# A change to a kernel

A Trainium2 kernel in raw Bass. Each change is traced through the code before it is run; then its result is given, and at the end why.

## The inputs

From the reference program:

~~~python
D_MODEL = 1024
BATCH = 1
SEQ = 512
DEPTH = 1
HEAD_DIM = 128
MIX_WIDTH = D_MODEL
GDN_WIDTH = MIX_WIDTH // 2
RET_WIDTH = MIX_WIDTH - GDN_WIDTH
GDN_HEADS = GDN_WIDTH // HEAD_DIM
RET_HEADS = RET_WIDTH // HEAD_DIM
SHORT_CONV = 4
FFN_CONV = 3
D_FF = ((8 * D_MODEL // 3 + 255) // 256) * 256
CHUNK = 64
RET_ROPE_BASE = 10000.0
EPS = 1e-6
IN_SPLITS = (GDN_WIDTH, GDN_WIDTH, GDN_WIDTH, GDN_WIDTH, GDN_HEADS, GDN_HEADS,
             RET_WIDTH, RET_WIDTH, RET_WIDTH, RET_WIDTH)
IN_COLS = 4 * GDN_WIDTH + 2 * GDN_HEADS + 4 * RET_WIDTH
DEPTH_2 = 2
N_ATTN_HEADS = 8
HEAD_DIM_2 = D_MODEL // 16
ATTN_DIM = N_ATTN_HEADS * HEAD_DIM_2
Q_BLOCK = 128
FORGET_BIAS_MEAN = 3.0
POOL_WINDOWS = (2, 4, 8, 16)
N_POOL_GROUPS = len(POOL_WINDOWS)
POOL_GROUP_DIM = D_MODEL // 8
POOL_DIM = N_POOL_GROUPS * POOL_GROUP_DIM
EVEN_IN_DIM = 3 * ATTN_DIM + N_ATTN_HEADS + POOL_DIM
EVEN_MIX_DIM = ATTN_DIM + POOL_DIM
CONV_DIM = D_MODEL
CONV_WIDTH = 31
D_FF_2 = 2816
def setup_inputs(seed=0):
    out = dict(first_inputs(seed))
    for name, value in second_inputs(seed + 1).items():
        if name != "x":
            out[name + "_2"] = value
    return out
def setup_inputs(seed=0):
    import zlib
    import numpy as np
    out = dict(_drawn_inputs(seed))
    spreads = {}
    factors = {'gdn_norm_w': 5.494,
     'mlp_norm_w': 3.598,
     'even_q_norm_g_2': 5.637,
     'even_k_norm_g_2': 4.501,
     'odd_dw_b_2': 3.266,
     'odd_ln_b_2': 6.625,
     'ffn_conv_b_2': 3.185}
    for name, (base, spread) in spreads.items():
        noise = np.random.default_rng([zlib.crc32(name.encode()), seed]).standard_normal(out[name].shape)
        drawn = base * np.exp(spread * noise) if base else spread * noise
        out[name] = __import__('jax').numpy.asarray(drawn.astype(out[name].dtype))
    for name, factor in factors.items():
        out[name] = (out[name] * factor).astype(out[name].dtype)
    return out
~~~

## The kernel

This version passes the check below. Parts that the changes do not touch are left out, as marked.

~~~python
from collections import namedtuple
from contextlib import ExitStack
import numpy as np
import concourse.bass as bass
from concourse import mybir
F32 = mybir.dt.float32
F32R = mybir.dt.float32r
ALU = mybir.AluOpType
ACT = mybir.ActivationFunctionType
AX = mybir.AxisListType.X
P = 128
S = 512
D = 1024
DK = D // P
TB = S // P
F_FF = 2816
FC = F_FF // P
HEADS = 4
AH, AD = 8, 64
TAPS_GDN, TAPS_FF, TAPS_DW = 4, 3, 31
# ... lines 21 to 36 left out
COLS = dict(attn_norm=DK, mlp_norm=DK, final_norm=DK, even_norm=DK, odd_norm=DK, ffn_norm0=DK, ffn_norm1=DK,
            ln_g=DK, ln_b=DK, dw_b=DK, pool_scale=len(WINDOWS), gdn_norm=1, q_norm=1, k_norm=1,
            a_log=1, ab_bias=1, b_f=1, gdn_conv=12 * TAPS_GDN, mlp_conv=2 * FC * TAPS_FF,
            ffn_conv0=2 * FC * TAPS_FF, ffn_conv1=2 * FC * TAPS_FF, ffn_bias0=2 * FC, ffn_bias1=2 * FC,
            dw=DK * TAPS_DW)
COL_AT, _at = {}, 0
for _n, _w in COLS.items():
    COL_AT[_n] = _at
    _at += _w
NCOLS = _at
DOWN = (("a", 8), ("b", 8), ("c", 6))
def feed_order(f):
    return [(f"{f}_up", i, BLK) for i in range(2 * FC)] + \
           [(f"{f}_down_{n}", m, w * P) for m in range(DK) for n, w in DOWN]
PIECES = [("w_in", i, BLK) for i in range(32)] + \
         [("out_ret", i, S) for i in range(DK)] + \
         [("out_gdn", i, S) for i in range(DK)] + feed_order("ff_a") + \
         [("even_in", i, BLK) for i in range(16)] + [("out_pool", i, S) for i in range(DK)] + \
         [("out_att", i, S) for i in range(DK)] + feed_order("ff_b") + \
         [("pw1", i, BLK) for i in range(2 * DK)] + [("pw2", i, BLK) for i in range(DK)] + feed_order("ff_c")
EVEN_BLOCKS = (("k", 0), ("q", 0), ("u", 0), ("k", 1), ("q", 1), ("u", 1), ("u", 2), ("k", 2), ("q", 2), ("u", 3), ("k", 3), ("q", 3))
FILL = EVEN_BLOCKS[3:] + (("out", 0), ("out", 1), ("out", 2), None, ("out", 3), ("out", 4), ("out", 5), ("out", 6), ("out", 7))
SLOTTED = len(FILL)
HALVED = FILL.index(None)
STEPS = HEADS * TB
NORMED = {1: 2, 2: 3, 5: 4, 6: 5, 8: 6, 9: 7}
FORGOTTEN = {0: 2, 3: 3, 5: 4, 7: 5, 10: 6, 11: 7}
LATE = {2: 0, 4: 1, 6: 2, 8: 3}
POOLS = {0: 0, 3: 1, 5: 2, 7: 3}
NPIECES = len(PIECES)
PIECE_AT = {(_n, _i): _at for _at, (_n, _i, _w) in enumerate(PIECES)}
NORMS = ("attn_norm", "mlp_norm", "even_norm", "ffn_norm0", "odd_norm", "ffn_norm1")
class Counts:
    def __init__(self):
        self.made, self.met, self.newest = {}, {}, None
    def give(self, sem):
        self.made[sem] = self.made.get(sem, 0) + 1
        self.newest = sem
        return sem
    def own(self, sem):
        return self.made[sem]
    def latest(self):
        return self.newest, self.made[self.newest]
    def due(self, sem, k=1):
        self.met[sem] = self.met.get(sem, 0) + k
        return self.met[sem]
def names(**members):
    return namedtuple("Names", members)(**members)
def packs(ch):
    return WHOLE if ch == DK - 1 else PACKED
GROUPS = 32 + 2 * DK + (2 * FC + DK) + 16 + 2 * DK + (2 * FC + DK) + 3 * DK + (2 * FC + DK)
CONV_AT = GROUPS - (2 * FC + DK) - 3 * DK
ROOT_COUNT = {0: 1, 1: 2, 3: 5, 4: 6, 5: 7}
SMALL = 2 * P
COMMON = 3 * DK * S + RAWS * BLK + 2 * RING * BLK + NCOLS + SMALL + 4 * S + DK + TB + 1
ARENA = 212800 // 4 - COMMON - 24
SEMS = """cols_ready cols_rest consts_ready mix_ready mask_ready decay_ready even_ready out_stored
 hi_ready lo_ready block_done evac eps_ready vec_step act_step
 nh_ready sq_ready nl_ready acc_done stat_done root_done root_stored rcol_ready wfe_ready
 sqb_ready accb_done second_sum
 tap_done conv_done silu_done glu_done ah_ready al_ready
# ... lines 98 to 104 stand in the diff
 f_for_act f_logged f_rows att_squared att_summed att_logged att_root att_scaled
 mixed_ready pooled pool_hi pool_low forget_ready scores_done scored powers weights_ready turned turned_ready
 att_done att_hi att_low
 sigmoid_done first_tap taps_done taps_used pivot_done pivot_ready
 u_chunks u_square u_squared ln_sums ln_done delta_ready variance rstd_ready ln_scaled ln_silu ln_hi ln_low""".split()
def allocate(nc, ctx):
    def sb(name, shape, dt=F32):
        return ctx.enter_context(nc.sbuf_tensor(name, shape, dt))
    consts = sb("consts", [P, SMALL])
    return names(
        res=sb("res", [P, DK, S]), nh=sb("nh", [P, DK, S], F32R), nl=sb("nl", [P, DK, S], F32R),
        raw=sb("raw", [P, RAWS, BLK]), wh=sb("wh", [P, RING, BLK], F32R), wl=sb("wl", [P, RING, BLK], F32R),
        cols=sb("cols", [P, NCOLS]), consts=consts, ones=consts[:, 0:P], ident=consts[:, P:2 * P],
        acc=sb("acc", [P, S]), r=sb("r", [P, S]), sq=sb("sq", [P, 2, S]), wfe=sb("wfe", [P, DK]), rcol=sb("rcol", [P, TB]),
        eps=sb("eps", [P, 1]),
        bank=[ctx.enter_context(nc.psum_tensor(f"bank{i}", [P, S], F32)) for i in range(8)],
        raw_ready=[ctx.enter_context(nc.semaphore(f"raw_ready{i}")) for i in range(RAWS)],
        packed=[ctx.enter_context(nc.semaphore(f"packed{i}")) for i in range(KEPT)],
        shifted=[ctx.enter_context(nc.semaphore(f"shifted{i}")) for i in range(KEPT)],
        row_ready=[ctx.enter_context(nc.semaphore(f"row_ready{i}")) for i in range(2)],
        x_ready=[ctx.enter_context(nc.semaphore(f"x_ready{i}")) for i in range(DK)],
        **{s: ctx.enter_context(nc.semaphore(s)) for s in SEMS})
def col(c, name, k=0, parts=P):
    at = COL_AT[name] + k
    return c.cols[0:parts, at:at + 1]
def odd_blocks(t, lv):
    return t.rearrange("p (b two w) -> p b two w", two=2, w=1 << lv)[:, :, 1, :]
def heads32(t):
    return t.rearrange("p (h n) -> p h n", n=Q)
def heads_view(t):
    return t.rearrange("p (h n) -> p h n", h=HEADS)
def tap_bank(ch):
    return 4 + ch % 2 if ch < DK - 2 else ch - (DK - 2)
def tensor_program(c, m1, ff, m2, cf, e):
    n = Counts()
    bank = c.bank
    held = {}
    at = dict(piece=0, group=0)
    def mm(out, lhsT, rhs, start, stop):
        return e.matmul(out, lhsT, rhs, start=start, stop=stop, skip_group_check=True)
    def split_product(out, wh, wl, xh, xl, start, stop):
        mm(out, wh, xh, start, False)
        mm(out, wh, xl, False, False)
        return mm(out, wl, xh, False, stop)
    def take(j):
        if j in held:
            e.wait_ge(c.evac, held[j] + 1)
        held[j] = at["group"]
        at["group"] += 1
    def vacate(j):
        if j in held:
            e.wait_ge(c.evac, held[j] + 1)
            del held[j]
    def piece(j, xh, xl, ks, first=True, last=True, ready=None, base=0):
        g = at["piece"]
        at["piece"] += 1
        e.wait_ge(c.lo_ready, g + 1)
        for i, k in enumerate(ks):
            if ready is not None:
                e.wait_ge(ready, base + k + 1)
            done = split_product(bank[j][:, :], c.wh[:, g % RING, i * P:(i + 1) * P], c.wl[:, g % RING, i * P:(i + 1) * P],
                                 xh[:, k, :], xl[:, k, :], first and i == 0, last and i == len(ks) - 1)
# ... lines 167 to 194 left out
    def token_pieces(ready=None, base=0, between=None, fn=None):
        for w in range(RING):
# ... lines 197 to 201 left out
            for t in range(TB):
                if w == 0:
                    take(t)
                for k in (2 * w, 2 * w + 1):
                    ts, ws = slice(t * P, (t + 1) * P), slice((k % 2) * S, (k % 2 + 1) * S)
# ... lines 207 to 215 left out
    def feed_forward(i):
# ... lines 217 to 223 left out
        for m in range(DK):
# ... lines 225 to 227 left out
            for p, (_, w) in enumerate(DOWN):
                piece(j, ff.yh, ff.yl, range(k0, k0 + w), first=p == 0, last=p == len(DOWN) - 1,
# ... lines 230 to 233 left out
        piece(j, yh, yl, range(HEADS), ready=ready, base=base)
# ... lines 235 to 242 left out
            token_sums(0)
        if s == 5:
            e.wait_ge(c.mix_ready, 16 * 2)
            e.wait_ge(c.gate_scaled, 1)
            mm(bank[4][0:64, :], m1.gate_sums, m1.ln, True, True).then_inc(n.give(c.gate_summed), 1)
    token_pieces()
    steps = [(h, j) for h in range(HEADS) for j in range(TB)]
    def ret_scores(s):
        h, j = steps[s]
        if s >= 2:
            e.wait_ge(c.ret_weighed, s - 1)
        mm(bank[2 + s % 2][:, 0:S - j * P], m1.rk[:, h, j * P:(j + 1) * P], m1.rq[:, h, j * P:S],
           True, True).then_inc(n.give(c.ret_scored), 1)
    def ret_output(s):
        h, j = steps[s]
        e.wait_ge(c.ret_weighed, s + 1)
        if j == 0 and h >= 2:
            e.wait_ge(c.ret_copied, h - 1)
        mm(bank[4 + h % 2][:, j * P:S], m1.rv[:, j, h * P:(h + 1) * P], m1.pt[:, s % 3, 0:S - j * P],
           j == 0, j == TB - 1).then_inc(n.give(c.ret_done), 1)
    def head_sum(i):
        e.wait_ge(c.head_squared, i + 1)
        if i >= 6:
            e.wait_ge(c.head_logged, i - 5)
        mm(bank[m1.sum_bank[i % 6]][:, :], c.ones[:, :], m1.hsq[i], True, True).then_inc(n.give(c.head_summed), 1)
    for i in range(12):
        j = i % 2 if i else 6
        take(j)
        piece(j, c.nh, c.nl, range(DK))
        if 1 <= i <= 8:
            ret_output(2 * i - 2)
            ret_output(2 * i - 1)
        if i < 8:
            if i == 0:
                vacate(2)
                vacate(3)
                e.wait_ge(c.rope_done, 2 * HEADS)
            ret_scores(2 * i)
            ret_scores(2 * i + 1)
        if i == 1:
            vacate(6)
            e.wait_ge(c.decay_rows, 1)
            for t in range(TB):
                done = e.transpose(bank[6][:, t * 64:(t + 1) * 64], m1.rows[0:64, t * P:(t + 1) * P], c.ident[0:64, 0:64])
            done.then_inc(n.give(c.gcols_done), 1)
        if i == 9:
            e.wait_ge(c.gcols_ready, 1)
            for q in range(4):
                head_sum(q)
        if i == 10:
            e.wait_ge(c.ret_copied, HEADS)
            for q in range(4, 6):
                head_sum(q)
        if i == 11:
            for q in range(6, 12):
                head_sum(q)
    hs = [slice(h * P, (h + 1) * P) for h in range(HEADS)]
    def four(j, fn):
        for h in range(HEADS):
            done = fn(h, bank[j][:, hs[h]])
        return done
# ... lines 304 to 310 stand in the diff
        piece(i % 2, c.nh, c.nl, range(DK))
        if 1 <= i <= TB:
            t, cs = i - 1, slice((i - 1) * P, i * P)
            if t == 0:
                e.wait_ge(c.head_logged, 12)
                e.wait_ge(c.head_scaled, 12)
            four(chunk_bank(t, 0), lambda h, o: e.transpose(o, m1.gk[:, h, cs], c.ident[:, :])).then_inc(n.give(c.chunk_ready), 1)
            four(chunk_bank(t, 1), lambda h, o: mm(o, m1.gk[:, h, cs], m1.gk[:, h, cs], True, True)).then_inc(n.give(c.chunk_ready), 1)
            four(chunk_bank(t, 2), lambda h, o: mm(o, m1.gk[:, h, cs], m1.gq[:, h, cs], True, True)).then_inc(n.give(c.chunk_ready), 1)
            if t == 0:
                e.wait_ge(c.gdn_silu, 12)
            four(chunk_bank(t, 3), lambda h, o: e.transpose(o, m1.gv[:, h, cs], c.ident[:, :])).then_inc(n.give(c.chunk_ready), 1)
    first = at["piece"]
    parts = iter([(i % 2, first + i - 6, k, DK, c.nh, c.nl) for i in (6, 7) for k in range(DK)] +
                 [(m % 2, first + 2 + m, k, HEADS, m1.yrh, m1.yrl) for m in range(DK) for k in range(HEADS)])
    def weights(count):
        for _ in range(count):
            j, g, k, ks, xh, xl = next(parts)
            if k == 0:
                take(j)
                e.wait_ge(c.lo_ready, g + 1)
                at["piece"] = g + 1
            if g == first + 2:
                e.wait_ge(c.ret_low, k + 1)
            ws = slice(k * P, (k + 1) * P)
            done = split_product(bank[j][:, :], c.wh[:, g % RING, ws], c.wl[:, g % RING, ws], xh[:, k, :], xl[:, k, :],
                                 k == 0, k == ks - 1)
            if k == ks - 1:
                done.then_inc(n.give(c.block_done), 1)
    def blocks_of(pair):
        return [(t, h, b, (t % 2) * HEADS + h) for t in (2 * pair, 2 * pair + 1) for h in range(HEADS) for b in range(NB)]
    def turn(lv, pair):
        e.wait_ge(c.level_done, 2 * (lv - 1) + pair + 1)
        for t, h, b, at8 in blocks_of(pair):
            rows, w = slice(b * Q, (b + 1) * Q), (t * HEADS + h) * Q
            done = mm(bank[2 + pair][rows, at8 * Q // 2:(at8 + 1) * Q // 2], m1.M[rows, t, h * P + b * Q:h * P + (b + 1) * Q],
                      odd_blocks(m1.U3[rows, w:w + Q], lv), True, True)
        done.then_inc(n.give(c.z_done), 1)
    def grow(lv, pair):
        e.wait_ge(c.z_ready, 2 * (lv - 1) + pair + 1)
        e.wait_ge(c.T_ready, 2 * (lv - 1) + pair + 1)
        for t, h, b, at8 in blocks_of(pair):
            rows, w, z = slice(b * Q, (b + 1) * Q), (t * HEADS + h) * Q, (t * HEADS + h) * Q // 2
            done = mm(bank[4 + pair][rows, at8 * Q // 2:(at8 + 1) * Q // 2], m1.T3[rows, w:w + Q],
                      m1.Z3[rows, z:z + Q // 2], True, True)
        done.then_inc(n.give(c.grown), 1)
    all16 = [(t, h, slice((t * HEADS + h) * Q, (t * HEADS + h + 1) * Q)) for t in range(TB) for h in range(HEADS)]
    def turn_pairs():
        e.wait_ge(c.level_done, 2 * LEVELS)
        for t, h, w in all16:
            for b in (0, 2):
                done = mm(bank[6][b * Q:(b + 1) * Q, w], m1.M[(b + 1) * Q:(b + 2) * Q, t, h * P + b * Q:h * P + (b + 1) * Q],
                          m1.U3[(b + 1) * Q:(b + 2) * Q, w], True, True)
        done.then_inc(n.give(c.far_done), 1)
    def grow_pairs():
        e.wait_ge(c.T_ready, 2 * LEVELS)
        e.wait_ge(c.far_z, 2)
        for t, h, w in all16:
            for b in (0, 2):
                rows = slice(b * Q, (b + 1) * Q)
                mm(bank[7][rows, w], m1.T3[rows, w], m1.Z5[rows, w], True, True)
            done = mm(bank[7][Q:2 * Q, w], m1.Z5[0:Q, w], m1.T3[0:Q, w], True, True)
        done.then_inc(n.give(c.far_done), 1)
    def turn_halves():
        e.wait_ge(c.far_taken, 9)
        for t in range(TB):
            for h in range(HEADS):
                at8 = (t % 2) * HEADS + h
                done = mm(bank[2 + t // 2][0:2 * Q, at8 * 2 * Q:(at8 + 1) * 2 * Q], m1.M[2 * Q:P, t, h * P:h * P + 2 * Q],
                          m1.U[2 * Q:P, t, h * P + 2 * Q:(h + 1) * P], True, True)
            if t % 2:
                done.then_inc(n.give(c.far_done), 1)
    def grow_halves():
        e.wait_ge(c.far_z, 4)
        for t in range(TB):
            for h in range(HEADS):
                at8, w = (t % 2) * HEADS + h, slice((t * HEADS + h) * 2 * Q, (t * HEADS + h + 1) * 2 * Q)
# ... lines 388 to 394 stand in the diff
        weights(3)
        grow(lv, 0)
        grow(lv, 1)
        weights(3)
    turn_pairs()
    weights(2)
    grow_pairs()
    weights(2)
    turn_halves()
    weights(1)
    grow_halves()
    weights(2)
    e.wait_ge(c.far_taken, 11)
    for t in range(1, TB):
        four(1 + t, lambda h, o: mm(o, m1.kbg[:, t, hs[h]], m1.U[:, t, hs[h]], True, True)).then_inc(n.give(c.nw_done), 1)
    weights(1)
    def chunk_sum(t):
        e.wait_ge(c.o_squared, t + 1)
        if 1 <= t < TB - 1:
            e.wait_ge(c.o_logged, t)
        mm(bank[6 if t == TB - 1 else 7][:, :], c.ones[:, :], m1.osq[t // (TB - 1)], True, True).then_inc(n.give(c.o_summed), 1)
    e.wait_ge(c.nw_ready, TB - 1)
    for t in range(TB):
        if t > 0:
            e.wait_ge(c.state_ready, t)
        for h in range(HEADS):
            o = bank[2][:, hs[h]]
            done = mm(o, m1.U[:, t, hs[h]], m1.vb[:, t, hs[h]], True, t == 0)
            if t > 0:
                done = mm(o, m1.nw[t][:, hs[h]], m1.state[t % 2][:, hs[h]], False, True)
        done.then_inc(n.give(c.u_done), 1)
        weights(2)
        e.wait_ge(c.u_ready, t + 1)
        if t < TB - 1:
            four(3, lambda h, o: mm(o, m1.kd[:, t, hs[h]], m1.u[:, hs[h]], True, True)).then_inc(n.give(c.ds_done), 1)
        if t >= 2:
            e.wait_ge(c.o_used, t - 1)
        for h in range(HEADS):
            o = bank[4 + t % 2][:, hs[h]]
            if t > 0:
                mm(o, m1.state[t % 2][:, hs[h]], m1.qd[:, h, t * P:(t + 1) * P], True, False)
            done = mm(o, m1.u[:, hs[h]], m1.qk[:, t, hs[h]], t == 0, True)
        done.then_inc(n.give(c.o_done), 1)
        if t >= 1:
            chunk_sum(t - 1)
    chunk_sum(TB - 1)
    weights(2 * HEADS)
    e.wait_ge(c.gdn_low, TB)
    for m in range(DK):
        down_slices(m % 2, m1.ygh, m1.ygl)
    feed_forward(1)
    small = dict(read=None)
    def small_product(lhsT, rhs, done, read, j=7):
        if j == 7:
            e.wait_ge(*small["read"])
            small["read"] = read
        else:
            vacate(j)
        mm(bank[j][:, :], lhsT, rhs, True, True).then_inc(n.give(done), 1)
    def att_sum(i, j=7):
        e.wait_ge(c.att_squared, i + 1)
# ... lines 456 to 626 left out
def scalar_program(c, m1, ff, m2, cf, d, e):
    n = Counts()
    bank = c.bank
    at = dict(feed=0, group=0)
    def act(out, in_, func, sem, **kw):
        return e.activation(out, in_, func, **kw).then_inc(n.give(sem), 1)
# ... lines 633 to 635 left out
    def feed():
# ... lines 637 to 644 left out
        act(c.wh[:, s % RING, 0:w], c.raw[:, s % RAWS, 0:w], ACT.Copy, c.hi_ready)
# ... lines 646 to 648 left out
    def root(i):
        e.wait_ge(c.stat_done, n.due(c.stat_done))
        act(c.r[:, :], bank[7][:, :], ACT.Ln, c.act_step, bias=c.eps[:, 0:1], scale=1.0 / D)
        settle()
        act(c.r[:, :], c.r[:, :], ACT.Exp, c.root_done, scale=-0.5)
    def chunk_split(i, k):
# ... lines 655 to 657 left out
        act(c.nh[:, k, :], c.res[:, k, :], ACT.Copy, c.nh_ready, scale=col(c, name, k) if i != 2 else c.wfe[:, k:k + 1])
# ... lines 659 to 661 left out
        if i == 2:
            if k >= 3:
                e.wait_ge(c.accb_done, k - 2)
            act(ff.accb if k == 0 else ff.sqb[k % 2], c.res[:, k, :], ACT.Square, c.sqb_ready, scale=col(c, "final_norm", k))
# ... lines 666 to 674 left out
    def head_root(src, dst, logged, rooted, count, scale):
        for q in range(count):
            act(dst(q), src(q), ACT.Ln, logged, bias=c.eps[:, 0:1], scale=scale)
        settle()
        for q in range(count):
            act(dst(q), dst(q), ACT.Exp, rooted, scale=-0.5)
    def feed_forward(i, conv, bias):
# ... lines 682 to 684 left out
        for b in range(blocks + 2):
            if b < blocks:
# ... lines 687 to 697 left out
                act(ff.conv[:, b % 4, :], ff.pad[:, b % 3, TAPS_FF - 1:], ACT.Identity if bias else ACT.Copy, c.tap_done,
                    scale=col(c, conv, b * TAPS_FF + TAPS_FF - 1), **kw)
# ... lines 700 to 702 left out
            if b % 2 == 1 and b >= 3:
                f = (b - 3) // 2
                e.wait_ge(c.glu_done, glus + f + 1)
                act(ff.yh[:, f, :], ff.conv[:, (2 * f + 1) % 4, :], ACT.Copy, c.ah_ready)
# ... lines 707 to 713 left out
    for k in range(DK):
# ... lines 715 to 717 left out
        act(c.nh[:, k, :], c.res[:, k, :], ACT.Copy, c.nh_ready, scale=col(c, NORMS[0], k))
# ... lines 719 to 735 left out
    act(m1.ln[0:64, :], m1.az[0:64, :], ACT.Exp, c.act_step, scale=-1.0)
# ... lines 737 to 743 left out
    def square_heads(src, first):
        for q in range(4):
            act(m1.hsq[first + q], src[:, q, :], ACT.Square, c.head_squared)
    def roots_of(first, count, scale):
        e.wait_ge(c.head_summed, first + count)
        head_root(lambda q: bank[m1.sum_bank[(first + q) % 6]][:, :], lambda q: m1.hsq[first + q], c.head_logged, c.head_root,
                  count, scale)
    for i in range(12):
        feed()
        group()
        act(m1.g[i // HEADS][:, i % HEADS, :], m1.pad[:, i % 3, TAPS_GDN - 1:TAPS_GDN - 1 + S], ACT.Copy, c.gdn_tap,
            scale=col(c, "gdn_conv", i * TAPS_GDN + TAPS_GDN - 1))
        if i == 2:
            e.wait_ge(c.gcols_done, 1)
            act(m1.gcols[:, :, :].rearrange("p t r -> p (t r)"), bank[6][:, 0:TB * 64], ACT.Copy, c.gcols_ready)
        if i in (3, 5, 7, 9):
            h = (i - 3) // 2
            e.wait_ge(c.ret_done, TB * h + TB)
            act(m1.oret[:, h, :], bank[4 + h % 2][:, :], ACT.Copy, c.ret_copied)
        if i in (3, 5):
            for h in ((0, 1) if i == 3 else (2, 3)):
                e.wait_ge(c.spread_taken, h + 1)
                act(m1.qd[:, h, :], m1.qd[:, h, :], ACT.Exp, c.spread_used)
        if i in (4, 6):
            first = 0 if i == 4 else 2
            e.wait_ge(c.dec_ready, 2 if i == 4 else HEADS + 1)
            for t in range(TB):
                for h in (first, first + 1):
                    act(m1.M[:, t, h * P:(h + 1) * P], m1.M[:, t, h * P:(h + 1) * P], ACT.Exp, c.act_step, scale=-1.0,
                        bias=m1.gcols[:, t, 32 + h:33 + h])
            pair = m1.qk[:, :, first * P:(first + 2) * P]
            act(pair, pair, ACT.Exp, c.act_step)
        if i == 6:
            act(m1.kds[:, :, :], m1.kds[:, :, :], ACT.Exp, c.act_step)
            act(m1.kbgs[:, :, :], m1.kbgs[:, :, :], ACT.Exp, c.act_step)
            act(m1.beta[:, :, :], m1.gcols[:, :, 32:32 + HEADS], ACT.Exp, c.decayed)
        if i == 8:
            square_heads(m1.gk, 0)
        if i in (4, 6):
            silu(i - 2)
        if 1 <= i <= 9 and i not in (3, 5):
            silu(i - 1)
        if i == 9:
            e.preload_act_table_set(ROOTS)
            e.wait_ge(c.ret_copied, HEADS)
            square_heads(m1.oret, 4)
        if i == 10:
            square_heads(m1.gq, 8)
            roots_of(0, 4, 1.0)
        if i == 11:
            roots_of(4, 2, 1.0 / P)
    roots_of(6, 2, 1.0 / P)
    roots_of(8, 4, 1.0)
    feed()
    for q in (9, 10, 11):
        silu(q)
    def ret_high(i):
        e.wait_ge(c.ret_mix, i + 1)
        act(m1.yrh[:, i, :], c.sq[:, i % 2, :], ACT.Copy, c.ret_hi)
    def gate_silu(i):
        group()
        if i < HEADS:
# ... lines 806 to 817 stand in the diff
    T6 = m1.T6.rearrange("p (a n) -> p a n", n=2 * Q)
    small = m1.U3.rearrange("p (a n) -> p a n", n=Q)
    e.wait_ge(c.cleared, 1 + TB)
    e.wait_ge(c.level_done, 2 * LEVELS)
    for b in (2, 3):
        rows = slice(b * Q, (b + 1) * Q)
        act(U16[rows, :, rows], small[rows], ACT.Copy, c.far_taken)
    feed()
    e.wait_ge(c.far_done, 1)
    rows = slice(2 * Q, 3 * Q)
    act(m1.Z5[rows, :], bank[6][rows, :], ACT.Copy, c.far_z)
    for b in (0, 1):
        rows = slice(b * Q, (b + 1) * Q)
        act(U16[rows, :, rows], small[rows], ACT.Copy, c.far_taken)
    e.wait_ge(c.T_ready, 2 * LEVELS)
    for b in (0, 1):
        rows = slice(b * Q, (b + 1) * Q)
        act(T6[rows, :, rows], m1.T3[rows, :].rearrange("p (a n) -> p a n", n=Q), ACT.Copy, c.far_taken)
    feed()
    e.wait_ge(c.far_done, 2)
    act(U16[0:Q, :, Q:2 * Q], bank[7][0:Q, :].rearrange("p (a n) -> p a n", n=Q), ACT.Copy, c.far_taken, scale=-1.0)
    e.wait_ge(c.far_done, 4)
    act(m1.Z6[:, S:2 * S], bank[3][0:2 * Q, :], ACT.Copy, c.far_z)
    e.preload_act_table_set(ROOTS)
    e.wait_ge(c.far_done, 6)
    act(U16[0:2 * Q, 2 * HEADS:, 2 * Q:P], bank[5][0:2 * Q, :].rearrange("p (a n) -> p a n", n=2 * Q), ACT.Copy, c.far_taken,
        scale=-1.0)
    feed()
    at["group"] += 8
    for t in range(1, TB):
        e.wait_ge(c.nw_done, t)
        act(m1.nw[t], bank[1 + t][:, :], ACT.Copy, c.nw_ready, scale=-1.0)
    def o_square(t):
        e.wait_ge(c.o_done, t + 1)
        act(m1.osq[t // (TB - 1)], bank[4 + t % 2][:, :], ACT.Square, c.o_squared)
    def o_root(t):
        e.wait_ge(c.o_summed, t + 1)
        if 1 <= t < TB - 1:
            e.wait_ge(c.o_used, t)
        ort = m1.ort[t // (TB - 1)]
        act(ort, bank[6 if t == TB - 1 else 7][:, :], ACT.Ln, c.o_logged, bias=c.eps[:, 0:1], scale=1.0 / P)
        settle()
        act(ort, ort, ACT.Exp, c.o_rooted, scale=-0.5)
    def o_high(t):
        e.wait_ge(c.o_mix, t + 1)
        act(m1.ygh[:, :, t * P:(t + 1) * P], heads_view(m1.o[t % 2]), ACT.Copy, c.o_hi)
    for t in range(TB):
        e.wait_ge(c.u_done, t + 1)
        act(m1.u, bank[2][:, :], ACT.Copy, c.u_ready)
        if t in (0, 2):
            feed()
        if t == TB - 1:
            o_square(t)
        if t >= 1:
            o_root(t - 1)
        if t < TB - 1:
            o_square(t)
        if t >= 2:
            o_high(t - 2)
    feed()
    o_root(TB - 1)
# ... lines 879 to 888 left out
    def att_root(i, j=7):
        e.wait_ge(c.att_summed, i + 1)
        act(m2.hsq[i % 2], bank[j][:, :], ACT.Ln, c.att_logged, bias=c.eps[:, 0:1], scale=1.0 / AD)
        settle()
        act(m2.hsq[i % 2], m2.hsq[i % 2], ACT.Exp, c.att_root, scale=-0.5)
    def pool_high(g):
        e.wait_ge(c.pooled, g + 1)
        act(m2.yph[:, g, :], bank[7][:, :], ACT.Copy, c.pool_hi, scale=col(c, "pool_scale", g))
    for w in range(RING):
        feed()
        if w == 1:
            e.wait_ge(c.stat_done, n.due(c.stat_done))
            act(m2.r1, bank[7][:, :], ACT.Ln, c.act_step, bias=c.eps[:, 0:1], scale=1.0 / D)
            settle()
            act(m2.q1, m2.r1, ACT.Exp, c.act_step, scale=-1.0)
            act(m2.r1, m2.r1, ACT.Exp, c.root_done, scale=-0.5)
            e.wait_ge(c.stat_done, n.due(c.stat_done))
            e.wait_ge(c.second_sum, 1)
            act(m2.q1, m2.q1, ACT.Ln, c.act_step, bias=c.eps[:, 0:1], scale=1.0 / D)
            settle()
            act(m2.q1, m2.q1, ACT.Exp, c.root_done, scale=-0.5)
    e.wait_ge(c.f_for_act, 1)
    act(m2.ln[0:AH, :], m2.az[0:AH, :], ACT.Exp, c.act_step, scale=-1.0)
# ... lines 912 to 922 left out
    def softmax(s):
        w = (s % TB + 1) * P
        for q in range(2):
            e.wait_ge(c.scored, 2 * s + q + 1)
            act(m2.p[s % 2][q][:, 0:w], m2.s[q][:, 0:w], ACT.Exp, c.powers, scale=-1.0, bias=m2.nmax[:, q:q + 1],
                accum_out=m2.sum[:, q:q + 1])
    def turn(s):
        w = (s % TB + 1) * P
        for q in range(2):
            e.wait_ge(c.turned, 2 * s + q + 1)
            act(m2.pt[s % 2][q][:, 0:w], bank[4 + q][:, 0:w], ACT.Copy, c.turned_ready)
    def pair_high(p):
        e.wait_ge(c.att_done, TB * (p + 1))
        act(m2.yah[:, p, :], bank[6][:, :], ACT.Copy, c.att_hi)
# ... lines 937 to 962 left out
    for ch in range(DK):
# ... lines 964 to 973 left out
        if ch < DK - 1:
            act(cf.y[:, ch % KEPT, :], cf.pad[:, q, TAPS_DW - 1:TAPS_DW - 1 + S], ACT.Identity, c.first_tap,
                scale=col(c, "dw", ch * TAPS_DW + TAPS_DW - 1), bias=col(c, "dw_b", ch))
        else:
            settle()
            act(cf.y[:, ch % KEPT, :], cf.pivot, ACT.Identity, c.first_tap, scale=-1.0, bias=col(c, "dw_b", ch))
        if ch == LAG + 1:
            e.wait_ge(c.pivot_done, 1)
            act(cf.pivot, bank[6][:, :], ACT.Copy, c.pivot_ready, scale=1.0 / P)
# ... lines 983 to 991 left out
    act(cf.mr, bank[6][:, :], ACT.Square, c.delta_ready, scale=1.0 / D)
    act(cf.delta, bank[6][:, :], ACT.Copy, c.delta_ready, scale=1.0 / D)
    e.wait_ge(c.variance, 1)
    act(cf.rstd, cf.rstd, ACT.Ln, c.act_step, bias=c.eps[:, 0:1])
    settle()
    act(cf.rstd, cf.rstd, ACT.Exp, c.rstd_ready, scale=-0.5)
    e.preload_act_table(ACT.Silu)
    for k in range(DK):
        e.wait_ge(c.ln_scaled, k + 1)
        act(cf.t[k % 3], cf.t[k % 3], ACT.Silu, c.ln_silu, bias=col(c, "ln_b", k), scale=col(c, "ln_g", k))
        settle()
        act(cf.yh[:, k, :], cf.t[k % 3], ACT.Copy, c.ln_hi)
# ... lines 1004 to 1012 left out
def vector_program(c, m1, ff, m2, cf, e):
    n = Counts()
    bank = c.bank
    at = dict(feed=0, piece=0)
    def tt(out, a, b, op, sem):
        return e.tensor_tensor(out, a, b, op).then_inc(n.give(sem), 1)
# ... lines 1019 to 1024 left out
    def clear(t, sem=None, value=0.0):
        e.memset(t, value).then_inc(n.give(sem or c.vec_step), 1)
# ... lines 1027 to 1059 left out
    def feed_forward(i, conv, last=False):
# ... lines 1061 to 1065 left out
        for b in range(blocks + 2):
# ... lines 1067 to 1075 left out
            if 1 <= b <= blocks:
# ... lines 1077 to 1079 left out
                stt(y, x[:, 1:1 + S], col(c, conv, p * TAPS_FF + 1), y, ALU.mult, ALU.add, c.vec_step)
# ... lines 1081 to 1094 left out
        for m in range(DK):
# ... lines 1096 to 1100 left out
            if not last:
# ... lines 1102 to 1121 left out
    def rope(s):
# ... lines 1123 to 1125 left out
        e.stream_shuffle(m1.ropes[2 + s % 2], x, [i ^ 1 for i in range(32)]).then_inc(n.give(c.vec_step), 1)
        tt(m1.ropes[s % 2], x, m1.cos, ALU.mult, c.vec_step)
        settle()
        tt(m1.ropes[2 + s % 2], m1.ropes[2 + s % 2], m1.sin, ALU.mult, c.vec_step)
# ... lines 1130 to 1147 left out
    ts(z, bank[4][0:64, :], col(c, "ab_bias", parts=64), ALU.add, c.vec_step)
    settle()
    ts(az, z, -1.0, ALU.mult, c.vec_step)
# ... lines 1151 to 1173 left out
    def convolve(i):
        x, y = m1.pad[:, i % 3, :], m1.g[i // HEADS][:, i % HEADS, :]
        e.wait_ge(c.gdn_tap, i + 1)
        for tap in (2, 1, 0):
            stt(y, x[:, tap:tap + S], col(c, "gdn_conv", i * TAPS_GDN + tap), y, ALU.mult, ALU.add,
                c.gdn_conv if tap == 0 else c.vec_step)
# ... lines 1180 to 1183 left out
    def decay_of(h):
        src = m1.qd[:, h, :].rearrange("p (t s) -> p t s", s=P)
        gc = m1.gcols[:, :, h:h + 1]
        tt(m1.d, src, gc.to_broadcast([P, TB, P]), ALU.subtract, c.vec_step)
        tt(m1.kds[:, :, h:h + 1], src[:, :, P - 1:P], gc, ALU.subtract, c.spread_taken)
        settle()
        tt(chunk_of_heads(m1.M, h), m1.d, m1.above.unsqueeze(1).to_broadcast([P, TB, P]), ALU.max, c.vec_step)
        tt(chunk_of_heads(m1.qk, h), m1.d, m1.below.unsqueeze(1).to_broadcast([P, TB, P]), ALU.min, c.dec_ready)
    def head_scale(i):
        e.wait_ge(c.head_root, i + 1)
        x = (m1.gk, m1.oret, m1.gq)[i // 4][:, i % 4, :]
        if i // 4 == 2:
            stt(x, x, float(P) ** -0.5, m1.hsq[i], ALU.mult, ALU.mult, c.head_scaled)
        else:
            tt(x, x, m1.hsq[i], ALU.mult, c.head_scaled)
    for i in range(12):
        arrive()
        if i >= 3:
            e.wait_ge(c.gdn_conv, i - 2)
        scaled(m1.pad[:, i % 3, TAPS_GDN - 1:TAPS_GDN - 1 + S], i % 2 if i else 6)
        feed()
        if i == 0:
            e.wait_ge(c.gates_logged, 1)
            e.wait_ge(c.ea_ready, 1)
            a, b = slice(0, HEADS), slice(32, 32 + HEADS)
            ts(m1.az[a, :], m1.z[a, :], 0.0, ALU.max, c.vec_step)
            ts(m1.az[b, :], m1.z[b, :], 0.0, ALU.min, c.vec_step)
            settle()
            tt(m1.az[a, :], m1.az[a, :], m1.ln[a, :], ALU.add, c.vec_step)
            tt(m1.rows[b, :], m1.az[b, :], m1.ln[b, :], ALU.subtract, c.vec_step)
            settle()
            ts(m1.az[a, :], m1.az[a, :], m1.ea[a, :], ALU.mult, c.vec_step, -1.0, ALU.mult)
            settle()
            for t in range(TB):
                cs = slice(t * P, (t + 1) * P)
                e.tensor_tensor_scan(m1.rows[a, cs], c.ones[a, :], m1.az[a, cs], 0.0, ALU.mult, ALU.add).then_inc(
                    n.give(c.decay_rows if t == TB - 1 else c.vec_step), 1)
            e.wait_ge(c.decay_ready, 16)
        if i < 8:
            ret_weigh(2 * i)
            ret_weigh(2 * i + 1)
        if i in (3, 5):
            e.wait_ge(c.gcols_ready, 1)
            if i == 3:
                e.wait_ge(c.mask_ready, 16)
                e.wait_ge(c.spread_ready, 16 * HEADS)
                decay_of(0)
                settle()
                decay_of(1)
            else:
                decay_of(2)
                settle()
                decay_of(3)
                tt(m1.kbgs[:, :, :], m1.gcols[:, :, 0:HEADS], m1.gcols[:, :, 32:32 + HEADS], ALU.add, c.dec_ready)
        if i == 7:
            e.wait_ge(c.decayed, 1)
            ts(m1.cd[:, :, :], m1.qd[:, :, :].rearrange("p h (t s) -> p t h s", s=P)[:, :, :, P - 1], 1.0, ALU.mult, c.vec_step)
        if i >= 1:
            convolve(i - 1)
        if i == 11:
            for q in range(4):
                head_scale(q)
    convolve(11)
    def over_tokens(t):
        return t.unsqueeze(2).to_broadcast([P, HEADS, P])
    def chunk(t):
# ... lines 1250 to 1261 stand in the diff
    def gate_block(i):
        arrive()
        if i < HEADS:
            scaled(c.sq[:, i % 2, :], i % 2)
        else:
            scaled(m1.gg[:, i - HEADS, :], i % 2)
    def columns(pair, w):
        return slice(pair * 2 * HEADS * w, (pair + 1) * 2 * HEADS * w)
    def flip(pair):
        settle()
        e.transpose(m1.T3[:, columns(pair, Q)], m1.U3[:, columns(pair, Q)]).then_inc(n.give(c.T_ready), 1)
    def first_level(pair):
        settle()
        for t in (2 * pair, 2 * pair + 1):
            for b in range(NB):
                rows = slice(b * Q, (b + 1) * Q)
                e.transpose(heads32(m1.T3[:, t * P:(t + 1) * P])[rows],
                            heads_view(m1.M[:, t, :])[rows, :, b * Q:(b + 1) * Q]).then_inc(n.give(c.vec_step), 1)
        settle()
        turned = m1.T3[:, columns(pair, Q)].rearrange("p (a b two) -> p a b two", b=Q // 2, two=2)[:, :, :, 1]
        z = m1.Z3[:, columns(pair, Q // 2)].rearrange("p (a w) -> p a w", w=Q // 2)
        tt(z, turned, m1.levels[:, 0:Q // 2].unsqueeze(1).to_broadcast([P, 2 * HEADS, Q // 2]), ALU.mult, c.vec_step)
        settle()
        u = odd_blocks(m1.U3[:, columns(pair, Q)], 0)
        tt(u, u, m1.Z3[:, columns(pair, Q // 2)].rearrange("p (b w) -> p b w", w=1), ALU.subtract, c.level_done)
        flip(pair)
    for i in range(TB + 1):
        if i in (2, 3):
            ret_low(i - 2)
            settle()
        gate_block(i)
        if i == 0:
            for q in range(4, 12):
                head_scale(q)
            settle()
        feed()
        if i:
            e.wait_ge(c.gate_silued, i)
            if i == 1:
                e.wait_ge(c.head_scaled, 12)
            tt(c.sq[:, (i - 1) % 2, :], c.sq[:, (i - 1) % 2, :], m1.oret[:, i - 1, :], ALU.mult, c.ret_mix)
            chunk(i - 1)
        if i in (2, 4):
            if i == 2:
                e.wait_ge(c.mask_ready, 16 * 3)
            first_level(i // 2 - 1)
    ret_low(2)
    def mask_turned(lv, pair):
        e.wait_ge(c.z_done, 2 * (lv - 1) + pair + 1)
        w = Q // 2
        tt(m1.Z3[:, columns(pair, w)].rearrange("p (a w) -> p a w", w=w),
           bank[2 + pair][:, 0:2 * HEADS * w].rearrange("p (a w) -> p a w", w=w),
           m1.levels[:, lv * w:(lv + 1) * w].unsqueeze(1).to_broadcast([P, 2 * HEADS, w]), ALU.mult, c.z_ready)
    def take_grown(lv, pair):
        e.wait_ge(c.grown, 2 * (lv - 1) + pair + 1)
        z = bank[4 + pair][:, 0:HEADS * Q]
        u = odd_blocks(m1.U3[:, columns(pair, Q)], lv)
        tt(u, u, z.rearrange("p (b w) -> p b w", w=1 << lv), ALU.subtract, c.level_done)
    U16 = m1.U.rearrange("p t (h n) -> p (t h) n", n=P)
    T6 = m1.T6.rearrange("p (a n) -> p a n", n=2 * Q)
# ... lines 1322 to 1325 left out
    for lv in range(LEVELS):
        if lv == 0:
            gate_block(TB + 1)
            clear(m1.T6, c.cleared)
            ret_low(3)
        else:
# ... lines 1332 to 1339 left out
            tt(m1.qd[:, lv - 1, :], m1.qd[:, lv - 1, :], m1.gq[:, lv - 1, :], ALU.mult, c.vec_step)
# ... lines 1341 to 1348 left out
    rows = slice(2 * Q, 3 * Q)
    ts(U16[rows, :, 3 * Q:P], bank[7][rows, :].rearrange("p (a n) -> p a n", n=Q), -1.0, ALU.mult, c.far_taken)
    rows = slice(Q, 2 * Q)
# ... lines 1352 to 1358 left out
    def o_mix(t):
# ... lines 1360 to 1364 left out
        tt(heads_view(m1.o[t % 2]), heads_view(m1.o[t % 2]), m1.gg[:, :, t * P:(t + 1) * P], ALU.mult, c.o_mix)
    def o_low(t):
        e.wait_ge(c.o_hi, t + 1)
        cs = slice(t * P, (t + 1) * P)
        tt(m1.ygl[:, :, cs], heads_view(m1.o[t % 2]), m1.ygh[:, :, cs].bitcast(F32), ALU.subtract, c.gdn_low)
    for t in range(TB):
        if t > 0 and t < TB - 1:
            e.wait_ge(c.o_done, t)
            tt(heads_view(m1.state[(t + 1) % 2]), heads_view(m1.state[t % 2]), over_tokens(m1.cd[:, t, :]), ALU.mult, c.vec_step)
# ... lines 1374 to 1383 left out
        if t >= 1:
            if t == 1:
                e.wait_ge(c.gate_silued, 2 * HEADS)
# ... lines 1387 to 1408 left out
    def rest(chunks):
        for k in chunks:
            stt(c.res[:, k, :], c.res[:, k, :], col(c, "final_norm", k), m2.r1, ALU.mult, ALU.mult, c.vec_step)
# ... lines 1412 to 1415 left out
    def forget(h):
        e.wait_ge(c.row_ready[h // 2 % 2], 32 * (h // 4 + 1))
        tt(heads_view(m2.ndiag[:, h % 4, :]), heads_view(m2.nrow[:, h % 4, :]),
           m2.causal.unsqueeze(1).to_broadcast([P, TB, P]), ALU.add, c.forget_ready)
    def pool(g):
        x, width, window = m2.pool[:, g % 2, :], 1, WINDOWS[g]
        while width < window:
            y = m2.win[:, 0 if width in (1, 4) else 1, :]
            settle()
            tt(y[:, 2 * width - 1:], x[:, 2 * width - 1:], x[:, width - 1:16 + S - width], ALU.add, c.vec_step)
# ... lines 1426 to 1430 left out
        stt(m2.mixed, x[:, 16:], 1.0 / window, u, ALU.mult, ALU.subtract, c.vec_step)
        settle()
        tt(m2.mixed[:, 0:16], x[:, 16:32], m2.count[:, g * 16:(g + 1) * 16], ALU.mult, c.vec_step)
# ... lines 1434 to 1464 left out
    ts(m2.qs[:, :], col(c, "q_norm"), float(AD) ** -0.5, ALU.mult, c.vec_step)
    clear(m2.unit[0:AH, :], value=1.0)
    e.wait_ge(c.gate_summed, 2)
    ts(z, bank[4][0:AH, :], col(c, "b_f", parts=AH), ALU.add, c.vec_step)
    settle()
    ts(az, z, -1.0, ALU.mult, c.vec_step)
# ... lines 1471 to 1473 left out
    ts(z, z, 0.0, ALU.min, c.vec_step)
    settle()
    tt(z, ln, z, ALU.subtract, c.vec_step)
# ... lines 1477 to 1491 left out
    def softmax(s):
        p, t = s // TB, s % TB
        lo, hi = t * P, (t + 1) * P
        for q in range(2):
# ... lines 1496 to 1499 left out
            src, out, nmax, part = bank[2 + q], m2.s[q], m2.nmax[:, q:q + 1], m2.part[:, q:q + 1]
            if t:
                settle()
                lowest(out[:, 0:lo], src[:, 0:lo], m2.nrow[:, h % 4, 0:lo], -NEG, part, c.vec_step)
                settle()
            lowest(out[:, lo:hi], src[:, lo:hi], m2.ndiag[:, h % 4, lo:hi], part if t else -NEG, nmax, c.scored)
    def normed(s):
        w = (s % TB + 1) * P
        for q in range(2):
            e.wait_ge(c.powers, 2 * s + q + 1)
            e.reciprocal(m2.rsum[:, q:q + 1], m2.sum[:, q:q + 1]).then_inc(n.give(c.vec_step), 1)
# ... lines 1511 to 1548 left out
    def last_taps(ch):
        x, y = cf.pad[:, ch % 2, :], cf.y[:, ch % KEPT, :]
        e.wait_ge(c.first_tap, ch + 1)
        for tap in range(TAPS_DW - 2, 4 * PACKED - 1, -1):
            if tap < TAPS_DW - 2:
                settle()
            stt(y, x[:, tap:tap + S], col(c, "dw", ch * TAPS_DW + tap), y, ALU.mult, ALU.add, c.vec_step)
    def finish(ch):
# ... lines 1557 to 1559 left out
        elif ch >= 2:
            settle()
            tt(y, y, cf.pivot, ALU.subtract, c.vec_step)
# ... lines 1563 to 1579 left out
        if ch == 1:
            tt(cf.sum1, cf.u[:, 0, :], cf.u[:, 1, :], ALU.add, c.vec_step)
        else:
            tt(cf.sum1, cf.sum1, cf.u[:, ch, :], ALU.add, c.vec_step if ch < DK - 2 else c.ln_sums)
# ... lines 1584 to 1587 left out
    for ch in range(DK):
# ... lines 1589 to 1595 left out
        tt(cf.gate[:, q, :], cf.gate[:, q, :], c.r[:, :], ALU.mult, c.vec_step)
# ... lines 1597 to 1617 left out
    def centre(k):
        tt(cf.u[:, k, :], cf.u[:, k, :], cf.delta, ALU.subtract, c.vec_step)
# ... lines 1620 to 1641 left out
    feed_forward(5, "ffn_conv1", last=True)
    assert at["piece"] == NPIECES
def sync_program(c, m1, m2, cf, d, out, e):
    n = Counts()
    def load(to, src, sem):
        e.dma_start(to, src).then_inc(sem, 16)
# ... lines 1648 to 1738 left out
def build(nc, d, out):
    with ExitStack() as ctx:
# ... lines 1741 to 1756 left out
        for name, shape in dict(gcols=(TB, 64), kds=(TB, HEADS), kbgs=(TB, HEADS), beta=(TB, HEADS), cd=(TB, HEADS)).items():
# ... lines 1758 to 1762 left out
        m1 = names(
# ... lines 1764 to 1773 left out
            oret=slots(A, 0, 4), kbg=slots(A, 4, 4), kd=slots(A, 8, 4), vb=slots(A, 12, 4), gg=slots(A, 0, 4),
# ... lines 1775 to 1778 left out
            **arena(ctx, "ret_low", 18 * S, yrl=([P, HEADS, S], F32R)), **arena(ctx, "ret_high", 35 * S, yrh=([P, HEADS, S], F32R)),
# ... lines 1780 to 1935 left out
~~~

## The check

Each version is built for the chip and then run in the instruction-level simulator with its race detector on. The run must end, and the outputs must be finite and agree with the reference within bounds. A version can fail by a data race, a semaphore race, a deadlock, NaN or inf, wrong values, a read of memory that it has not written, or a refusal by the build. The simulator fills memory that was never written with NaN and refuses most reads of bytes that still belong to an earlier tile.

## Change 1, to the kernel above

~~~diff
--- before.py
+++ after.py
@@ -98,7 +98,7 @@
  gate_loaded gate_weights gate_parts gate_scaled gate_summed ea_ready gates_for_act gates_logged rope_done
  ret_scored ret_weighed ret_done ret_copied decay_rows gcols_done gcols_ready rows_stored spread_ready spread_taken spread_used dec_ready decayed
  gdn_tap gdn_conv gdn_silu head_squared head_summed head_logged head_root head_scaled
- chunk_ready chunk_used gate_silued ret_mix ret_hi ret_low
+ chunk_ready chunk_used chunk_scaled gate_silued ret_mix ret_hi ret_low
  z_done z_ready grown level_done T_ready cleared far_done far_z far_taken
  nw_done nw_ready u_done u_ready ds_done state_ready
  o_done o_squared o_summed o_logged o_rooted o_used o_mix o_hi gdn_low
@@ -304,7 +304,11 @@
     def chunk_bank(t, g):
         i = 4 * t + g
         if i >= 6:
-            e.wait_ge(c.chunk_used, i - 5)
+            t0, g0 = divmod(i - 6, 4)
+            if g0 in (1, 2):
+                e.wait_ge(c.chunk_used, 2 * t0 + g0)
+            else:
+                e.wait_ge(c.chunk_scaled, 2 * t0 + (2 if g0 else 1))
         return 2 + i % 6
     for i in range(6):
         take(i % 2)
@@ -388,7 +392,8 @@
                 done = mm(bank[4 + t // 2][0:2 * Q, at8 * 2 * Q:(at8 + 1) * 2 * Q], m1.T6[:, w], m1.Z6[:, w], True, True)
             if t % 2:
                 done.then_inc(n.give(c.far_done), 1)
-    e.wait_ge(c.chunk_used, 4 * TB)
+    e.wait_ge(c.chunk_used, 2 * TB)
+    e.wait_ge(c.chunk_scaled, 2 * TB)
     for lv in range(1, LEVELS):
         turn(lv, 0)
         turn(lv, 1)
@@ -806,12 +811,21 @@
             act(c.sq[:, i % 2, :], c.sq[:, i % 2, :], ACT.Silu, c.gate_silued)
         else:
             act(m1.gg[:, i - HEADS, :], m1.gg[:, i - HEADS, :], ACT.Silu, c.gate_silued)
+    def chunk_scale(t):
+        for g, dst, factors, last in ((0, m1.kbg, m1.kbgs, False), (0, m1.kd, m1.kds, True), (3, m1.vb, m1.beta, True)):
+            e.wait_ge(c.chunk_ready, 4 * t + g + 1)
+            for h in range(HEADS):
+                hs = slice(h * P, (h + 1) * P)
+                act(dst[:, t, hs], bank[2 + (4 * t + g) % 6][:, hs], ACT.Copy,
+                    c.chunk_scaled if last and h == HEADS - 1 else c.act_step, scale=factors[:, t, h:h + 1])
+    e.wait_ge(c.decayed, 1)
     for i in range(TB + 3):
         if i:
             feed()
         gate_silu(i)
         if 1 <= i <= HEADS:
             ret_high(i - 1)
+            chunk_scale(i - 1)
     feed()
     gate_silu(TB + 3)
     U16 = m1.U.rearrange("p t (h n) -> p (t h) n", n=P)
@@ -1250,12 +1264,8 @@
         def src(g):
             e.wait_ge(c.chunk_ready, 4 * t + g + 1)
             return bank[2 + (4 * t + g) % 6]
-        b = heads_view(src(0)[:, :])
-        tt(heads_view(m1.kbg[:, t, :]), b, over_tokens(m1.kbgs[:, t, :]), ALU.mult, c.vec_step)
-        tt(heads_view(m1.kd[:, t, :]), b, over_tokens(m1.kds[:, t, :]), ALU.mult, c.chunk_used)
         tt(m1.M[:, t, :], src(1)[:, :], m1.M[:, t, :], ALU.mult, c.chunk_used)
         tt(m1.qk[:, t, :], src(2)[:, :], m1.qk[:, t, :], ALU.mult, c.chunk_used)
-        tt(heads_view(m1.vb[:, t, :]), heads_view(src(3)[:, :]), over_tokens(m1.beta[:, t, :]), ALU.mult, c.chunk_used)
     def ret_low(h):
         e.wait_ge(c.ret_hi, h + 1)
         tt(m1.yrl[:, h, :], c.sq[:, h % 2, :], m1.yrh[:, h, :].bitcast(F32), ALU.subtract, c.ret_low)
~~~

### Trace

**1. The diff in order.**
- `SEMS`: one new semaphore, `chunk_scaled`.
- Tensor, `chunk_bank`: the reuse wait on banks 2..7 is split between `chunk_used` and `chunk_scaled`.
- Tensor, before the levels: `chunk_used >= 16` becomes `chunk_used >= 8` plus `chunk_scaled >= 8`.
- Scalar: new `chunk_scale(t)` reads chunk banks g=0 and g=3 and writes `kbg`, `kd`, `vb`, with 12 activations per chunk. One `decayed` wait is added.
- Vector, `chunk`: loses three multiplies and the waits for g=0 and g=3. It keeps `M` and `qk`.

**2. Do the new counts match the increments?** Per chunk, Vector gives `chunk_used` twice (`M` gives 2t+1, `qk` gives 2t+2). Scalar gives `chunk_scaled` on the last head of `kd` (2t+1) and on the last head of `vb` (2t+2). The new formula, by hand:
- Index 6: t0=0, g0=0, `chunk_scaled` 1 (kd 0). Index 7: g0=1, `chunk_used` 1 (M 0).
- Index 8: `chunk_used` 2. Index 9: g0=3, `chunk_scaled` 2 (vb 0).
- Index 10: t0=1, g0=0, `chunk_scaled` 3. Index 11: `chunk_used` 3.
- Index 12: `chunk_used` 4. Index 13: `chunk_scaled` 4.
- Index 14: t0=2, g0=0, `chunk_scaled` 5. Index 15: `chunk_used` 5.

Each names the last reader of the same bank six indices earlier. For g=0 the bank is read by `kbg` and then `kd`. ScalarE's queue is strict FIFO, and the increment rides on the eighth activation. Final totals are 8 and 8, so banks 2..7 are all released before `turn(1, 0)`.

**3. Can two engines share a bank?** Bank is `2 + (4t+g) % 6`. For t=0 Scalar reads 2 and 5, Vector reads 3 and 4. For t=1 Scalar reads 6 and 3, Vector 7 and 2. Bank 3 at index 7 is written only after M 0 was read, and Scalar waits for `chunk_ready` 8 before reading it. Bank 2 at index 6 is written after `chunk_scaled` 1 and read by Vector after `chunk_ready` 7. No two engines overlap in a bank.

**4. Is the activation legal?** `act(dst[:, t, hs], bank[...][:, hs], ACT.Copy, ..., scale=factors[:, t, h:h + 1])` has [128,128] input and output and a [128,1] scale. `ACT.Copy` with a per-partition scale already occurs (`scale=col(c, "gdn_conv", ...)`), and PSUM sources too. Head h of the bank is columns hP..(h+1)P, the same factor that `over_tokens` broadcast. `kbgs` belongs to `kbg`, `kds` to `kd`, `beta` to `vb`, as before. The values are the same product.

**5. Are the factors finished?** `kds`, `kbgs` and `beta` are exponentiated on Scalar at i=6, the last giving `c.decayed`. Could the new read on the same engine run ahead? `e.wait_ge(c.decayed, 1)` stands before the gate loop, and the ACTIVATEs before that increment are earlier in a strict FIFO. Vector formerly relied on the same semaphore. Closed.

**6. What lay in the destination slots?** `kbg`, `kd`, `vb` are slots 4..15 of the arena. The placement of `hsq` and `g` is left out. Scalar's first write waits for `chunk_ready` 1. Tensor gives that after `head_logged >= 12` and `head_scaled >= 12`, so head sums, logs and Vector's last `hsq` reads are complete. The `convolve` work on Vector precedes `head_scale(4..11)` in its queue. Between `head_scale(11)` and the old `chunk(0)`, the printed Vector lines touch `c.sq` and the weight feed, not slots 4..15. Nothing printed leaves an unordered predecessor.

**7. Can it deadlock?** Scalar at i=1: `feed`, `gate_silu(1)`, `ret_high(0)`, then chunk 0 needs `chunk_ready` 4. Tensor gives that after piece 1 and waits on `gdn_silu` 12, which `silu(9..11)` gave before the loop. Vector at i=1 needs only `gate_silued` 1 before giving `ret_mix` 1. At i=2, Tensor index 6 waits on kd 0 and index 7 on M 0, both issued in trip 1. At i=3, indices 8..11 wait on values up to 3, given in trips 1 and 2. At i=4, indices 12..15 wait on values up to 5, given by trip 3. Every wait points to an earlier trip. Scalar's feed in trip i precedes its wait for chunk i-1, which needs Tensor's piece i. The bodies of `feed` and `group` are left out, but feeds keep their order and `chunk_scale(i - 1)` needs nothing that a later feed supplies, provided the feed lead is not below what trip i already gave. No cycle appears. After the loop, Tensor's waits for 8 and 8 are met by trip 4.

**8. Who reads the results?** Tensor reads `kbg` in the `nw` products, `kd` for `ds_done` and `vb` for `u_done`, all behind `chunk_scaled >= 8`. No printed Vector line reads them. Later overwriters behind a Tensor reader inherit that order.

**9. Which waits went with the removed block?** Vector no longer waits for 4t+1 or 4t+4. Waiting for 4t+3 covers 4t+1, since matmuls complete in program order. The lost one is 4t+4, the transposes of `m1.gv`. After `chunk(3)` Vector has seen only 15, so the `gv` transpose of t=3 may still be running while Vector does `first_level(1)` (writing `T3`, `Z3`, `U3`) and `ret_low(2)` (writing `yrl`, slots 18..21). Does any of these, or `U`, share bytes with `gv`? The clear of `T6` stands after `gate_block(TB + 1)`, whose `arrive()` presumably waits for piece 5, issued after those transposes, and that would cover it. `U` is cleared in unprinted lines, as `cleared, 1 + TB` implies. The addresses of `gv`, `U`, `T3` and `U3` are unprinted too. This stays open and cannot be called a fault. Earlier chunks have the same gap, but Vector's next `gate_block` waits for a later piece.

**10. Remaining waits of Vector.** `first_level` reads `M` after `settle()`. `c.sq` reuse is guarded by `ret_low`'s `ret_hi` wait. The `gg` writes over `oret` start at gate block 4, after the `oret` product of trip 4's predecessor. None leaned on the removed multiplies.

**11. Weighing.** The counts, banks, operands and the progress of all three engines hold. The riskiest new access is Scalar's write of `kbg` over old arena slots, closed by `chunk_ready` 1 behind `e.wait_ge(c.head_scaled, 12)`. The remaining doubt is the dropped wait for the last `gv` transpose, which would be a data race only if the hidden layout puts an early-written Vector buffer on `gv`. The forecast is a pass.

Verdict before the run: it passes the check (chance of passing: 75 in 100).

### Result

The version passed the check. It also gave the right result on a Trainium2 chip.

## Why change 1 passed

A near version failed with a data race:

~~~text
PsumBankConflict: PSUM bank conflict (core 0): Activation READ(bank2) and the earlier DVE READ(bank2) both use PSUM bank 2, partitions 0-31, and nothing orders them: the earlier instruction is DVE instruction #204 and engine Activation is only synchronized with DVE instructions through #203.
Prior Instruction I-11949 : DVE TensorTensor wait:S[chunk_ready]>=1 out=[dt.float32@mixer1_arena_set+2048:[[26437, 128], [1, 512]]] in=[dt.float32@bank2_set:[[512, 128], [1, 512]], dt.float32@mixer1_arena_set+26384:[[26437, 128], [1, 4], [0, 128]]] op=AluOpType.mult  update:S[chunk_used]++1
[cut]
~~~

From that version to this one:

~~~diff
--- before.py
+++ after.py
@@ -306,7 +306,7 @@
         if i >= 6:
             t0, g0 = divmod(i - 6, 4)
-            if g0 < 3:
-                e.wait_ge(c.chunk_used, 3 * t0 + g0 + 1)
-            if g0 in (0, 3):
+            if g0 in (1, 2):
+                e.wait_ge(c.chunk_used, 2 * t0 + g0)
+            else:
                 e.wait_ge(c.chunk_scaled, 2 * t0 + (2 if g0 else 1))
         return 2 + i % 6
@@ -393,5 +393,5 @@
             if t % 2:
                 done.then_inc(n.give(c.far_done), 1)
-    e.wait_ge(c.chunk_used, 3 * TB)
+    e.wait_ge(c.chunk_used, 2 * TB)
     e.wait_ge(c.chunk_scaled, 2 * TB)
     for lv in range(1, LEVELS):
@@ -813,10 +813,10 @@
             act(m1.gg[:, i - HEADS, :], m1.gg[:, i - HEADS, :], ACT.Silu, c.gate_silued)
     def chunk_scale(t):
-        for g, dst, factors in ((0, m1.kd, m1.kds), (3, m1.vb, m1.beta)):
+        for g, dst, factors, last in ((0, m1.kbg, m1.kbgs, False), (0, m1.kd, m1.kds, True), (3, m1.vb, m1.beta, True)):
             e.wait_ge(c.chunk_ready, 4 * t + g + 1)
             for h in range(HEADS):
                 hs = slice(h * P, (h + 1) * P)
-                act(dst[:, t, hs], bank[2 + (4 * t + g) % 6][:, hs], ACT.Copy, c.chunk_scaled if h == HEADS - 1 else c.act_step,
-                    scale=factors[:, t, h:h + 1])
+                act(dst[:, t, hs], bank[2 + (4 * t + g) % 6][:, hs], ACT.Copy,
+                    c.chunk_scaled if last and h == HEADS - 1 else c.act_step, scale=factors[:, t, h:h + 1])
     e.wait_ge(c.decayed, 1)
     for i in range(TB + 3):
@@ -1265,6 +1265,4 @@
             e.wait_ge(c.chunk_ready, 4 * t + g + 1)
             return bank[2 + (4 * t + g) % 6]
-        b = heads_view(src(0)[:, :])
-        tt(heads_view(m1.kbg[:, t, :]), b, over_tokens(m1.kbgs[:, t, :]), ALU.mult, c.chunk_used)
         tt(m1.M[:, t, :], src(1)[:, :], m1.M[:, t, :], ALU.mult, c.chunk_used)
         tt(m1.qk[:, t, :], src(2)[:, :], m1.qk[:, t, :], ALU.mult, c.chunk_used)
~~~

The easiest place to break was a chunk's bank for g=0. It is read twice, for `kbg` and for `kd`. Here both reads are in `chunk_scale`, `((0, m1.kbg, m1.kbgs, False), (0, m1.kd, m1.kds, True), ...`, so one engine reads that bank. Vector keeps only `src(1)` and `src(2)`.

The near version left `tt(heads_view(m1.kbg[:, t, :]), b, ...)` on Vector while Scalar read the same bank for `kd`. Both waited only on `chunk_ready` >= 1. The message names that pair: Activation READ(bank2) against DVE #204, with Activation synchronized through #203 only. The rule, that two reads also conflict, comes from the message and from the Trainium skill's PSUM page. The page reports `PSUM_COLLISION` and mostly wrong data on trn2 for ScalarE reads against VectorE reads. The near version itself on a chip: not run.

Refills stay safe because `chunk_bank` names the engine that read the bank: g0 of 1 or 2 waits for `chunk_used` 2*t0+g0, otherwise for `chunk_scaled` 2*t0+1 or +2. The increment for g=0 rides on the last `kd` activation, after the four `kbg` ones. The final waits for 8 and 8 release all banks, and `e.wait_ge(c.decayed, 1)` covers the factors.

The trace in hindsight. The forecast was right. Steps 2 and 3 decided it: every bank has one reading engine per fill, and the recounted waits for indices 6 to 15 are correct.

Step 7 has two false phrases. Vector at i=1 "needs only `gate_silued` 1": it also waits for its own `head_scaled` 12, and `gate_block(1)` calls `arrive()`. "Every wait points to an earlier trip": `chunk_scale(i - 1)` and `chunk(i - 1)` wait for `chunk_ready` values that Tensor gives in the same trip i. Tensor's refill waits do point to earlier trips, so the conclusion stands.

Steps 6, 7 and 9 leaned on unprinted layout or on the bodies of `feed` and `arrive`. The simulator run found no race or deadlock, which settles for that run the lost wait on the last `gv` transpose. The separate chip run gave the right result.

To carry over. When reads of PSUM banks move from Vector to Scalar, list every reader of each bank fill: two engines that only read it, in the same quadrant, still need an order, and each refill must be ordered after the last reader, here by a wait on that reader's semaphore with its new count.
